# A change to a kernel

A Trainium2 kernel in raw Bass. Each change is traced through the code before it is run; then its result is given, and at the end why.

## The inputs

From the reference program:

~~~python
D_MODEL = 1024
BATCH = 1
SEQ = 512
DEPTH = 1
CHUNK = 64
Q_BLOCK = 128
MEM_LEN = 256
EPS = 1e-6
SSM_WIDTH = D_MODEL
SSM_GROUP = 16
SSM_GROUPS = SSM_WIDTH // SSM_GROUP
SSM_STATE = 64
DT_MIN = 1e-3
DT_MAX = 1e-1
DA_HEADS = 8
DA_HEAD_DIM = D_MODEL // (2 * DA_HEADS)
DA_V_DIM = 2 * DA_HEAD_DIM
DA_QK_WIDTH = DA_HEADS * 2 * DA_HEAD_DIM
DA_WIDTH = DA_HEADS * DA_V_DIM
ROPE_THETA = 10000.0
XA_HEADS = 4
XA_HEAD_DIM = D_MODEL // XA_HEADS
D_FF = 4 * D_MODEL
COL_SSM = SSM_WIDTH
COL_Q = COL_SSM + DA_QK_WIDTH
COL_K = COL_Q + DA_QK_WIDTH
COL_V = COL_K + DA_WIDTH
IN_COLS = COL_V + 2 * D_MODEL
F32 = jnp.float32
DEPTH_2 = 2
N_BRANCH = 4
BRANCH_WIDTH = D_MODEL // N_BRANCH
HEAD_DIM = 64
NSA_HEADS = BRANCH_WIDTH // HEAD_DIM
NSA_CMP_LEN = 32
NSA_CMP_STRIDE = 16
NSA_CMP_HIDDEN = 2 * HEAD_DIM
NSA_SEL_LEN = 64
NSA_N_SEL = 16
NSA_WINDOW = 512
NSA_FORCE_BONUS = 1.0e4
POOL_WINDOWS = (2, 4, 8, 16)
POOL_GROUP = BRANCH_WIDTH // len(POOL_WINDOWS)
CONV_WIDTH = 3
def setup_inputs(seed=0):
    out = dict(first_inputs(seed))
    for name, value in second_inputs(seed + 1).items():
        if name != "x":
            out[name + "_2"] = value
    return out
def setup_inputs(seed=0):
    import zlib
    import numpy as np
    out = dict(_drawn_inputs(seed))
    spreads = {}
    factors = {'b_gate': 8.0,
     'ssm_lambda_re': 64.0,
     'ssm_lambda_im': 26.776,
     'ssm_log_dt': 27.16,
     'ssm_b_re': 38.184,
     'ssm_b_im': 37.8,
     'ssm_c_re': 37.68,
     'ssm_c_im': 37.496,
     'b_glu': 8.0,
     'da_lambda_k2': 2.72,
     'fox_f_bias_2': 34.28,
     'cmp_pos_2': 7.67,
     'cmp_b1_2': 43.005,
     'cmp_b2_2': 25.975,
     'pool_scale_2': 2.956}
    for name, (base, spread) in spreads.items():
        noise = np.random.default_rng([zlib.crc32(name.encode()), seed]).standard_normal(out[name].shape)
        drawn = base * np.exp(spread * noise) if base else spread * noise
        out[name] = __import__('jax').numpy.asarray(drawn.astype(out[name].dtype))
    for name, factor in factors.items():
        out[name] = (out[name] * factor).astype(out[name].dtype)
    return out
~~~

## The kernel

This version passes the check below. Parts that the changes do not touch are left out, as marked.

~~~python
from contextlib import ExitStack
import numpy as np
import concourse.bass as bass
from concourse import mybir
F32 = mybir.dt.float32
F32R = mybir.dt.float32r
ALU = mybir.AluOpType
ACT = mybir.ActivationFunctionType
AX = mybir.AxisListType
P = 128
D = 1024
T = 512
KT = D // P
TT = T // P
MEM = 256
EPS = 1e-6
MASKED = -1e30
HEADS = 8
DH = 64
GROUPS, STATE, GW = 64, 64, 16
PAIRS = GROUPS // 2
PPB = 4
LO, HI = 16, 32
LAM_INIT = 0.8 - 0.6
XH = 4
XD = D // XH
LAYERS = 2
NH = 4
CMP_LEN, CMP_STRIDE = 32, 16
NC = (T - CMP_LEN) // CMP_STRIDE + 1
NBR = 4
Q_U, Q_HEAD, Q_GB = 0, 2, 10
Q_GLU, Q_DA, Q_SSM, Q_MIX = 12, 14, 16, 18
Q_KX, Q_VX, Q_XQ, Q_XO = 20, 22, 24, 26
Q_FF, Q_L2 = 28, 44
FF_ORDER = ((1, 0), (1, 1), (2, 0), (1, 2), (2, 1), (1, 3), (2, 2), (2, 3))
S_H0, S_YSG, S_YA, S_MEMN, S_YS2, S_MG, S_HX, S_OX, S_HF, S_L2 = (KT * i for i in range(10))
S_H, S_OBR, S_ACC, SL = (KT * i for i in range(4))
QL = 19
Q_END = Q_L2 + LAYERS * QL
V_MIX_PRE, V_BGATE, V_SSMD, V_BGLU, V_MIX_POST = 0, 8, 24, 32, 40
V_X_PRE, V_MEM, V_X_POST, V_FF_PRE, V_FF_POST = 48, 56, 64, 72, 80
V_HEADNORM, V_LQ1, V_LK1, V_LQ2, V_LK2, V_FINAL = 88, 89, 90, 91, 92, 93
V_LRE, V_LIM, V_LDT = 101, 133, 165
V_END = 197
L_NORM, L_POOL, L_CONV, L_FBIAS, L_B1, L_B2K = 0, 8, 10, 16, 17, 19
L_END = 20
C_ID, C_CAUSAL, C_CHUNK, C_SWAP = 0, 128, 256, 384
C_CMP = 512
C_VALID = 640
C_FQ, C_FK, C_NFK = 644, 645, 646
C_INV = 648
C_W = 680
C_END = 682
def build(nc, x_in, mem_in, weights, vecs, lvecs, consts, rope1, rope2, b_pad, c_pad,
          cmp_w1, cmp_pos, cmp_w2k, cmp_w2v, cmp_b2v, pool_w, out):
    ctx = ExitStack()
    with ctx:
        place = {"end": 16512}
        def sb(name, cols):
            place[name] = place["end"]
            place["end"] += -(-4 * cols // 32) * 32
            assert place["end"] <= 229344
            return nc.alloc_sbuf_tensor_at(name, [P, cols], F32, offset=place[name])
        def rounded(name, home, first, n, width=T):
            t = nc.alloc_sbuf_tensor_at(name, [P, n * width], F32R, offset=place[home] + 4 * T * first)
            return t[:, :].rearrange("p (k t) -> p k t", k=n, t=width)
        def sem(name):
            return ctx.enter_context(nc.semaphore(name))
        def sems(name, n):
            return [sem(f"{name}{i}") for i in range(n)]
        def blocks(ap, n, width=T):
            return ap.rearrange("p (k t) -> p k t", k=n, t=width)
        X = blocks(sb("residual", KT * T)[:, :], KT)
        H_ = sb("normed", KT * T)
        H = blocks(H_[:, :], KT)
        SLOTS = sb("weight_slots", 4 * KT * P)
        slot = [blocks(SLOTS[:, s * KT * P:(s + 1) * KT * P], KT, P) for s in range(4)]
        U_ = sb("u_region", KT * T)
        U = blocks(U_[:, :], KT)
        R = sb("wide_region", 32 * T)
        RB = blocks(R[:, :], 32)
        R3 = sb("work_region", 16 * T)
        WB = blocks(R3[:, :], 16)
        V_ = sb("v_region", KT * T)
        VB = blocks(V_[:, :], KT)
        TAB = sb("rope_tables", 2 * T)
        COS, SIN = TAB[:, 0:T], TAB[:, T:2 * T]
        EX = blocks(sb("attention_work", 11 * T)[:, :], 11)
        VEC = sb("vectors", V_END)
        LVEC = sb("layer_vectors", L_END)
        CON = sb("constants", C_END)
        SMALL = sb("small", 240)
# ... lines 94 to 96 left out
        HALF = SMALL[:, 20:52]
        HVAR, HR0, HRT, HRS = (SMALL[:, 52 + 32 * i:84 + 32 * i] for i in range(4))
        NMAX, RSUM, RINV = SMALL[:, 180:184], SMALL[:, 184:188], SMALL[:, 188:192]
        LAMP, LAME, NLAM, HN08 = SMALL[:, 192:194], SMALL[:, 194:196], SMALL[:, 196:197], SMALL[:, 197:198]
        ONE_ROW = SMALL[0:1, 200:232]
        bank = [ctx.enter_context(nc.psum_tensor(f"bank{i}", [P, T], F32)) for i in range(8)]
        TMP = [WB[:, i, :] for i in range(4)]
        ROT = [[WB[:, 6 + 2 * d + c, :] for c in range(2)] for d in range(2)]
        SS = [[WB[:, 10 + 2 * d + c, :] for c in range(2)] for d in range(2)]
        PTMP = [WB[:, 14 + c, :] for c in range(2)]
        S5C = R[:, 24 * T:32 * T]
        CT = S5C[:, 0:2048].rearrange("p (n c m) -> p n c m", n=PAIRS, c=2)
        BL = [S5C[:, 2048 + 256 * q:2304 + 256 * q].rearrange("p (c m) -> p c m", c=2) for q in range(PPB)]
        CL = [S5C[:, 3072 + 256 * q:3328 + 256 * q].rearrange("p (c m) -> p c m", c=2) for q in range(PPB)]
        LOT = V_[:, 0:1024].rearrange("p (n c i) -> p n c i", n=PAIRS, c=2)
        HIT = V_[:, 1024:3072].rearrange("p (n c j) -> p n c j", n=PAIRS, c=2)
        PREP = V_[:, 3072:4096].rearrange("p (a n) -> p a n", a=32)
        RADIUS = PREP[:, 0, :]
        def weight_parts(name, home, first):
            return [[rounded(f"{name}_{part}{i}", home, first + 4 * n + 2 * i, KT, P) for i in range(2)]
                    for n, part in enumerate(("hi", "lo"))]
        W_HEADS = weight_parts("head_weight", "wide_region", 8)
        W_MAIN = weight_parts("weight", "attention_work", 0)
        H1_HI, H1_LO = rounded("h1_hi", "normed", 0, 8), rounded("h1_lo", "residual", 0, 8)
        YSG_HI, YSG_LO = rounded("gelu_hi", "wide_region", 24, 8), rounded("gelu_lo", "work_region", 0, 8)
        YA_HI, YA_LO = rounded("ya_hi", "work_region", 8, 8), rounded("ya_lo", "wide_region", 16, 8)
        MEMN_HI, MEMN_LO = rounded("memn_hi", "normed", 0, KT, MEM), rounded("memn_lo", "normed", 4, KT, MEM)
        YS2_HI, YS2_LO = rounded("ys2_hi", "wide_region", 24, 8), rounded("ys2_lo", "u_region", 0, 8)
        MG_HI, MG_LO = rounded("mg_hi", "v_region", 0, 8), rounded("mg_lo", "work_region", 0, 8)
        HX_HI, HX_LO = rounded("hx_hi", "wide_region", 16, 8), rounded("hx_lo", "wide_region", 8, 8)
        OX_HI, OX_LO = rounded("ox_hi", "v_region", 0, 8), rounded("ox_lo", "normed", 0, 8)
        H_HI, H_LO = rounded("h_hi", "v_region", 0, 8), rounded("h_lo", "normed", 0, 8)
        F_HI = [rounded(f"ff_hi{i}", "wide_region", 16 * i + 8, 8) for i in range(2)]
        F_LO = [rounded(f"ff_lo{i}", "wide_region", 16 * i, 8) for i in range(2)]
        OBR_HI, OBR_LO = rounded("obr_hi", "work_region", 0, 8), rounded("obr_lo", "wide_region", 24, 8)
        ACC_HI, ACC_LO = rounded("acc_hi", "v_region", 0, 8), rounded("acc_lo", "u_region", 0, 8)
        QRAW, QSW, KRAW, KSW, QH, KH, VH = (EX[:, i, :] for i in range(7))
        PR = [EX[:, 7, :], EX[:, 8, :]]
        VT_H = WB[:, 5, :]
        PC = WB[:, 4, :]
        PTB = [EX[:, 9, :], EX[:, 10, :]]
        YA = RB[:, 16:24, :]
        YS2 = U
        PAIR = [EX[:, 8, :], EX[:, 9, :]]
        MG = WB[:, 0:8, :]
        SQ = WB[:, 8:16, :]
        MEMRAW, MEMN = blocks(V_[:, 2048:4096], KT, MEM), blocks(H_[:, 2048:4096], KT, MEM)
        MSQ = blocks(V_[:, 0:2048], KT, MEM)
        VT_X = [RB[:, 24, :], RB[:, 25, :]]
        KX, VX = blocks(U_[:, 0:2048], KT, MEM), blocks(U_[:, 2048:4096], 2, D)
        YB = RB[:, 0:8, :]
        HX, QX = RB[:, 8:16, :], RB[:, 24:32, :]
        YF = U
        RELU = [EX[:, 8 + i, :] for i in range(3)]
        APR, APT = [EX[:, 8, :], EX[:, 9, :]], [EX[:, 10, :], WB[:, 15, :]]
        NQ, KS, KW, VSW = WB[:, 0:2, :], WB[:, 2, :], WB[:, 3, :], WB[:, 4, :]
        VT = [RB[:, 6, :], RB[:, 7, :]]
        FQ, FK, FV = WB[:, 5:7, :], WB[:, 7:9, :], WB[:, 9:11, :]
        FCQ, FCK, KCVC = WB[:, 11, :], WB[:, 12, :], WB[:, 13, :]
        CW = R3[:, 14 * T:15 * T]
        G12 = CW[:, 0:64].rearrange("p (t g) -> p t g", t=TT)
        HID, KCR, KC, VC, KCT = CW[:, 64:128], CW[:, 128:128 + NC], CW[:, 160:160 + NC], CW[:, 192:256], CW[:, 256:320]
        RAW, RTMP = RB[:, 8:11, :], RB[:, 11:14, :]
        FZ, FL = RB[:, 14, :], RB[:, 15, :]
        FLAT = R[:, 16 * T:16 * T + CMP_LEN * NC].rearrange("p (l n) -> p l n", l=CMP_LEN)
        LW = R[:, 18 * T:20 * T]
        W2K, W2V, B2V, POS = LW[:, 0:128], LW[:, 128:192], LW[0:1, 192:256], LW[:, 256:288]
        PW = LW[:, 288:544].rearrange("p (b n) -> p b n", b=2)
        PA, PB = R[:, 20 * T:20 * T + 528], R[:, 20 * T + 528:20 * T + 1056]
        CP = R[:, 20 * T + 1056:20 * T + 1570]
        W1 = R[:, 24 * T:32 * T].rearrange("p (l n) -> p l n", l=CMP_LEN)
        PIN, CX, CB, CC = RB[:, 0:2, :], RB[:, 2:4, :], RB[:, 4:6, :], RB[:, 6:8, :]
        OBR = RB[:, 24:32, :]
        ACC = U
        ML = [RB[:, 4 * i:4 * i + 4, :] for i in range(6)] + [WB[:, 8 + 4 * i:12 + 4 * i, :] for i in range(2)]
        w_full, mm_done, evac_done = sems("w_full", 4), sems("mm_done", 4), sems("evac_done", 4)
        x_loaded, consts_in, mem_loaded, rope2_in, out_stored = (
            sem("x_loaded"), sem("consts_in"), sem("mem_loaded"), sem("rope2_in"), sem("out_stored"))
        x_again = sem("x_again")
        const_ready = sem("const_ready")
        hv_ready, hv_turned, v_turned, v_used, g_turned = (
            sem("hv_ready"), sem("hv_turned"), sem("v_turned"), sem("v_used"), sem("g_turned"))
        w_hi, w_lo = sems("w_hi", 4), sems("w_lo", 4)
        t_ready, hi_ready, lo_ready = sem("t_ready"), sem("hi_ready"), sem("lo_ready")
        sq_ready, ms_ready, var_ready = sem("sq_ready"), sem("ms_ready"), sem("var_ready")
        rstd_ready, bc_ready, bc_used = sem("rstd_ready"), sem("bc_ready"), sem("bc_used")
        x_ready = sem("x_ready")
        cl_zero, prep_dt, prep_exp, prep_arg, prep_sin, prep_done = (
            sem("cl_zero"), sem("prep_dt"), sem("prep_exp"), sem("prep_arg"), sem("prep_sin"), sem("prep_done"))
        ct_in = sem("ct_in")
        bl_full = sems("bl_full", PPB)
        bu_ready, bu_used, tab_ready, ss_ready = sem("bu_ready"), sem("bu_used"), sem("tab_ready"), sem("ss_ready")
        cl_ready, y_done, y_used = sem("cl_ready"), sem("y_done"), sem("y_used")
        lam_prod, lam_sum, lam_exp = sem("lam_prod"), sem("lam_sum"), sem("lam_exp")
        rope_done, da_scores, da_max, da_exp = sem("rope_done"), sem("da_scores"), sem("da_max"), sem("da_exp")
        da_probs, da_turned, da_copied, da_pv, da_out = (
            sem("da_probs"), sem("da_turned"), sem("da_copied"), sem("da_pv"), sem("da_out"))
# ... lines 194 to 211 left out
        def bank_free(pe, quad, s):
            if s >= 2:
                pe.wait_ge(evac_done[s - 2], quad + 1)
            elif not (isinstance(quad, int) and quad == 0):
                pe.wait_ge(evac_done[s + 2], quad)
        def gemm(pe, quad, s, hi, lo, width=T, stage=None, part=range(KT), parts=W_MAIN):
            if part[0] == 0:
                pe.wait_ge(w_lo[s], quad + 1)
# ... lines 220 to 228 left out
            if part[-1] == KT - 1:
                mm.then_inc(mm_done[s], 1)
        def turn_values(pe, quad, s, n, src, to, tiles=TT):
            pe.wait_ge(evac_done[s], quad + 1)
            for t in range(tiles):
                mm = pe.transpose(to[:, t * P:(t + 1) * P], src[:, t * P:(t + 1) * P], ident)
            mm.then_inc(v_turned, 1)
        def both(pe, quad, hi, lo, stage, width=T, norm=None):
            for i in range(2):
                for s in range(4):
                    gemm(pe, quad + i, s, hi, lo, width, stage if i == 0 and s == 0 else None)
                    if norm is not None and 4 * i + s:
                        norm_sum_block(pe, norm, 4 * i + s - 1)
            if norm is not None:
                norm_sum_block(pe, norm, KT - 1)
        def weight_hi(act, quad, s, parts=W_MAIN):
            act.wait_ge(w_full[s], 16 * quad + 16)
            if s >= 2:
                act.wait_ge(mm_done[s - 2], quad + 1)
            elif not (isinstance(quad, int) and quad == 0):
                act.wait_ge(mm_done[s + 2], quad)
            act.activation(parts[0][s % 2], slot[s], ACT.Copy).then_inc(w_hi[s], 1)
        def weight_lo(eng, quad, s, parts=W_MAIN):
            eng.wait_ge(w_hi[s], quad + 1)
            eng.tensor_tensor(parts[1][s % 2], slot[s], parts[0][s % 2].bitcast(F32),
                              ALU.subtract).then_inc(w_lo[s], 1)
        def ahead(act, quad, s, parts=W_MAIN):
            if s < 2:
                weight_hi(act, quad, s + 2, parts)
            else:
                weight_hi(act, quad + 1, s - 2, parts)
        def round_hi(act, stage, k, hi, t):
            act.wait_ge(t_ready, stage + (k + 1))
            act.activation(hi, t, ACT.Copy).then_inc(hi_ready, 1)
        def rest_lo(dve, stage, k, lo, t, hi):
            dve.wait_ge(hi_ready, stage + (k + 1))
            dve.tensor_tensor(lo, t, hi.bitcast(F32), ALU.subtract).then_inc(lo_ready, 1)
        def squares(act, src, width=T, to=SQ):
            for k in range(KT):
                act.activation(to[:, k, 0:width], src[:, k, 0:width], ACT.Square).then_inc(sq_ready, 1)
        def squares_of_sum(act, adds):
            for k in range(KT):
                act.wait_ge(x_ready, KT * (adds - 1) + (k + 1))
                act.activation(SQ[:, k, :], X[:, k, :], ACT.Square).then_inc(sq_ready, 1)
        def norm_sum_block(pe, n, k, tiles=TT, squared=SQ):
            if k == 0 and not (isinstance(n, int) and n == 0):
                pe.wait_ge(var_ready, n)
            pe.wait_ge(sq_ready, n * KT + (k + 1))
            for t in range(tiles):
                mm = pe.matmul(bank[6][:, t * KT + k:t * KT + k + 1], squared[:, k, t * P:(t + 1) * P], ones,
                               start=True, stop=True)
            if k == KT - 1:
                mm.then_inc(ms_ready, 1)
        def norm_sums(pe, n, tiles=TT, squared=SQ):
            for k in range(KT):
                norm_sum_block(pe, n, k, tiles, squared)
        def norm_mean(dve, n, tiles=TT):
            dve.wait_ge(ms_ready, n + 1)
            if not (isinstance(n, int) and n == 0):
                dve.wait_ge(rstd_ready, n)
            dve.tensor_reduce(VAR[:, 0:tiles], bank[6][:, 0:tiles * KT].rearrange("p (t k) -> p t k", t=tiles),
                              AX.X, ALU.add)
            dve.drain()
            dve.tensor_scalar(VAR[:, 0:tiles], VAR[:, 0:tiles], 1.0 / D, EPS, ALU.mult,
                              ALU.add).then_inc(var_ready, 1)
        def root(pool, v, r0, rt, rs):
            pool.tensor_tensor(r0, v, HALF[:, 0:v.shape[-1]], ALU.pow)
            pool.drain()
            pool.tensor_tensor(rt, r0, r0, ALU.mult)
            pool.drain()
            pool.tensor_tensor(rt, rt, v, ALU.mult)
            pool.drain()
            pool.tensor_scalar(rt, rt, -0.5, 1.5, ALU.mult, ALU.add)
            pool.drain()
            return pool.tensor_tensor(rs, rt, r0, ALU.mult)
        def norm_root(pool, n, tiles=TT):
            pool.wait_ge(var_ready, n + 1)
            if not (isinstance(n, int) and n == 0):
                pool.wait_ge(bc_ready, n)
            root(pool, VAR[:, 0:tiles], R0[:, 0:tiles], RT[:, 0:tiles],
                 RSTD[:, 0:tiles]).then_inc(rstd_ready, 1)
        def norm_spread(pe, n, tiles=TT):
            pe.wait_ge(rstd_ready, n + 1)
            if not (isinstance(n, int) and n == 0):
                pe.wait_ge(bc_used, n)
            for t in range(tiles):
                mm = pe.matmul(bank[7][:, t * P:(t + 1) * P],
                               RSTD[:, t:t + 1].to_broadcast([P, P]), ident, start=True, stop=True)
            mm.then_inc(bc_ready, 1)
        def norm_apply(dve, n, dst, src, gain, width=T):
            dve.wait_ge(bc_ready, n + 1)
            for k in range(KT):
                op = dve.scalar_tensor_tensor(dst[:, k, 0:width], src[:, k, 0:width], gain[:, k:k + 1],
                                              bank[7][:, 0:width], ALU.mult, ALU.mult)
            op.then_inc(bc_used, 1)
            return op
        def norm_split(dve, n, stage, t, hi, lo, src, gain, width=T):
            dve.wait_ge(bc_ready, n + 1)
            for k in range(KT + 2):
                if k < KT:
                    dve.scalar_tensor_tensor(t[:, k, 0:width], src[:, k, 0:width], gain[:, k:k + 1],
                                             bank[7][:, 0:width], ALU.mult, ALU.mult).then_inc(t_ready, 1)
                if k >= 2:
                    rest_lo(dve, stage, k - 2, lo[:, k - 2, :], t[:, k - 2, :], hi[:, k - 2, :])
            dve.sem_inc(bc_used, 1)
        def residual_add(dve, n, y, gain):
            dve.wait_ge(bc_ready, n + 1)
            for k in range(KT + 1):
                if k < KT:
                    op = dve.scalar_tensor_tensor(y[:, k, :], y[:, k, :], gain[:, k:k + 1], bank[7][:, :],
                                                  ALU.mult, ALU.mult)
                if k == KT - 1:
                    op.then_inc(bc_used, 1)
                if k:
                    dve.tensor_tensor(X[:, k - 1, :], X[:, k - 1, :], y[:, k - 1, :], ALU.add).then_inc(x_ready, 1)
                dve.drain()
        def copy_out(act, quad, s, dst, scale=1.0):
            act.wait_ge(mm_done[s], quad + 1)
            act.activation(dst, bank[s % 2][:, 0:dst.shape[-1]], ACT.Copy, scale=scale).then_inc(evac_done[s], 1)
        def one(ap, i):
            if isinstance(i, int):
                return ap[:, i, :]
            return ap[:, bass.ds(i, 1), :].rearrange("p a t -> p (a t)")
        def column(i):
            return VEC[:, i:i + 1] if isinstance(i, int) else VEC[:, bass.ds(i, 1)]
        def vec(col, n=KT):
            return VEC[:, col:col + n]
        def heads(eng, body):
            with eng.Fori(0, HEADS - 1) as b:
                body(b, False)
            body(HEADS - 1, True)
        STEPS = [(h, j, kind) for h in range(NH) for j in range(TT) for kind in ("cmp", "slc", "win", "fox")]
        NS = len(STEPS)
        FILL = 32
        def filler(i):
            if i >= NS:
                return []
            return [divmod(h, 2) for h in range(2 * i * FILL // NS, 2 * (i + 1) * FILL // NS)]
        block = ctx.enter_context(nc.Block())
        @block.sync
        def _(sp):
            for s in range(4):
                sp.dma_start(slot[s], weights[s]).then_inc(w_full[s], 16)
            with sp.Fori(1, Q_END) as quad:
                for s in range(4):
                    src = sp.snap(quad * 4 + s)
                    need = sp.snap(quad + 0)
                    sp.wait_ge(w_lo[s], need)
                    sp.dma_start(slot[s], weights[bass.ds(src, 1)].rearrange("a p k n -> (a p) k n")).then_inc(w_full[s], 16)
            sp.wait_ge(bc_used, 10)
            sp.dma_start(out, H).then_inc(out_stored, 16)
            sp.wait_ge(out_stored, 16)
        @block.tensor
        def _(pe):
            pe.wait_ge(const_ready, 1)
            norm_sums(pe, 0)
            pe.wait_ge(lam_prod, 1)
            for c in range(2):
                mm = pe.matmul(bank[5][:, c:c + 1], LAMP[:, c:c + 1].to_broadcast([P, P]), ones, start=True, stop=True)
            mm.then_inc(lam_sum, 1)
            norm_spread(pe, 0)
            for quad in range(Q_U, Q_HEAD + 1):
                for s in range(4):
                    gemm(pe, quad, s, H1_HI, H1_LO, T, S_H0 if quad == 0 and s == 0 else None, parts=W_HEADS)
            def head_values(hd, src=VT_H):
                pe.wait_ge(hv_ready, hd + 1)
                for t in range(TT):
                    mm = pe.transpose(bank[1][:, t * P:(t + 1) * P], src[:, t * P:(t + 1) * P], ident)
                mm.then_inc(hv_turned, 1)
# ... lines 398 to 401 left out
            def da_score(b, j, c):
                m = 8 * b + 2 * j + c
                if j == 0 and c == 0:
                    pe.wait_ge(rope_done, b + 1)
                pe.wait_ge(da_exp, m + 1)
                rows = slice(DH * c, DH * c + DH)
                pe.matmul(bank[5][:, 0:(j + 1) * P], QH[rows, j * P:(j + 1) * P], KH[rows, 0:(j + 1) * P],
                          start=True, stop=False)
                pe.matmul(bank[5][:, j * P:(j + 1) * P], ident, CON[:, C_CHUNK:C_CHUNK + P],
                          start=False, stop=True).then_inc(da_scores, 1)
            def da_turn(b, j):
                pe.wait_ge(da_probs, 4 * b + j + 1)
                pe.wait_ge(da_copied, 4 * b + j + 1)
                for t in range(j + 1):
                    mm = pe.transpose(bank[6][:, t * P:(t + 1) * P], PC[:, t * P:(t + 1) * P], ident)
                mm.then_inc(da_turned, 1)
            def da_values(b, j):
                if j == 0:
                    pe.wait_ge(da_out, b + 1)
                    pe.wait_ge(evac_done[3], b + (Q_HEAD + 1))
                pe.wait_ge(da_copied, 4 * b + j + 2)
                for t in range(j + 1):
                    mm = pe.matmul(bank[7][:, j * P:(j + 1) * P], VH[:, t * P:(t + 1) * P],
                                   PTB[j % 2][:, t * P:(t + 1) * P], start=(t == 0), stop=(t == j))
                mm.then_inc(da_pv, 1)
            def s5_in(b, q):
                pe.wait_ge(bl_full[q], 16 * b + 16)
                pe.wait_ge(bu_used, 4 * b + q + 1)
                for c in range(2):
                    mm = pe.matmul(bank[2 + c][:, :], BL[q][:, c, :], one(U, b), start=True, stop=True)
                mm.then_inc(bu_ready, 1)
            def s5_out(b, q):
                pe.wait_ge(ss_ready, 4 * b + q + 3)
                pe.wait_ge(cl_ready, 4 * b + q + 1)
                if q == 0:
                    pe.wait_ge(y_used, b + 1)
                for c in range(2):
                    mm = pe.matmul(bank[4][:, :], CL[q][:, c, :], SS[q % 2][c], start=(q == 0 and c == 0),
                                   stop=(q == PPB - 1 and c == 1))
                mm.then_inc(y_done, 1)
# ... lines 442 to 515 left out
            def xa_score(i):
                h, j = divmod(i, TT)
                if i >= 2:
                    pe.wait_ge(xa_exp, i - 1)
                for k in range(2):
                    mm = pe.matmul(bank[2 + i % 2][:, 0:MEM], QX[:, 2 * h + k, j * P:(j + 1) * P],
                                   KX[:, 2 * h + k, :], start=(k == 0), stop=(k == 1))
                mm.then_inc(xa_scores, 1)
            def xa_turn(i):
                pe.wait_ge(xa_probs, i + 1)
                if i >= 2:
                    pe.wait_ge(xa_copied, i - 1)
                for k in range(2):
                    mm = pe.transpose(bank[4 + i % 2][:, k * P:(k + 1) * P], APR[i % 2][:, k * P:(k + 1) * P], ident)
                mm.then_inc(xa_turned, 1)
            def xa_values(i):
                h, j = divmod(i, TT)
                if j == 0 and h >= 1:
                    pe.wait_ge(lo_ready, S_OX + 2 * h)
                pe.wait_ge(xa_copied, i + 1)
                for e in range(2):
                    for k in range(2):
                        mm = pe.matmul(bank[6 + e][:, j * P:(j + 1) * P],
                                       VX[:, k, h * XD + e * P:h * XD + (e + 1) * P],
                                       APT[i % 2][:, k * P:(k + 1) * P], start=(k == 0), stop=(k == 1))
                mm.then_inc(xa_pv, 1)
# ... lines 542 to 651 left out
                def turn(i):
                    h, j, kind = STEPS[i]
                    pe.wait_ge(at_probs, L * NS + (i + 1))
                    pe.wait_ge(at_copied, L * NS + (i + 1))
                    to = bank[4 + i % 2]
                    if kind == "cmp":
                        mm = pe.transpose(to[0:NC, 0:P], APR[i % 2][:, 0:NC], ident)
                    else:
                        for t in range(j + 1):
                            mm = pe.transpose(to[:, t * P:(t + 1) * P], APR[i % 2][:, t * P:(t + 1) * P], ident)
                    mm.then_inc(at_turned, 1)
# ... lines 663 to 704 left out
                            pe.matmul(to, w_h[:, k, :], OBR_HI[:, k, :], start=(k == 2 * i), stop=False)
                            pe.matmul(to, w_h[:, k, :], OBR_LO[:, k, :], start=False, stop=False)
                            mm = pe.matmul(to, w_l[:, k, :], OBR_HI[:, k, :], start=False,
                                           stop=(k == 2 * i + 1))
                    mm.then_inc(mm_done[s], 1)
                both(pe, q0 + 17, ACC_HI, ACC_LO, SL * L + (S_L2 + S_ACC), norm=L + 8)
            norm_spread(pe, 9)
        @block.scalar
        def _(act):
            act.dma_start(X, x_in).then_inc(x_loaded, 16)
            act.dma_start(VEC[:, :], vecs).then_inc(consts_in, 16)
            act.dma_start(CON[:, :], consts).then_inc(consts_in, 16)
            act.dma_start(TAB[:, :], rope1).then_inc(consts_in, 16)
            act.sem_inc(da_exp, 1)
            act.sem_inc(da_copied, 1)
            act.sem_inc(da_out, 1)
            act.sem_inc(at_exp, 2)
            act.sem_inc(at_copied, 2)
            act.sem_inc(at_out, 2)
            act.wait_ge(x_loaded, 16)
            squares(act, X)
            weight_hi(act, Q_U, 0, W_HEADS)
            weight_hi(act, Q_U, 1, W_HEADS)
            act.wait_ge(consts_in, 48)
            act.activation(PREP[:, 1, :], vec(V_LDT, PAIRS), ACT.Exp).then_inc(prep_dt, 1)
            act.wait_ge(lam_sum, 1)
            act.activation(LAME, bank[5][:, 0:2], ACT.Exp).then_inc(lam_exp, 1)
            for k in range(KT):
                round_hi(act, S_H0, k, H1_HI[:, k, :], X[:, k, :])
            for blk in range(KT):
# ... lines 735 to 742 left out
            def gate_b(blk):
                s = blk % 4
                act.wait_ge(mm_done[s], Q_GB + blk // 4 + 1)
                act.activation(RB[:, 8 + blk, :], bank[s % 2][:, :], ACT.Identity,
                               bias=column(V_BGATE + 8 + blk)).then_inc(evac_done[s], 1)
            def head_evac(hd, s):
                if s < 3:
# ... lines 750 to 761 left out
                elif s == 2:
                    act.activation(one(RB, hd), bank[0][:, :], ACT.Identity,
                                   bias=column(hd + V_BGATE)).then_inc(evac_done[s], 1)
                else:
                    act.wait_ge(hv_turned, hd + 1)
                    act.activation(VH, bank[1][:, :], ACT.Copy).then_inc(evac_done[s], 1)
            def head_values(hd, dst=VT_H):
                ahead(act, hd + Q_HEAD, 3, W_HEADS)
                act.wait_ge(mm_done[3], hd + (Q_HEAD + 1))
                act.activation(dst, bank[1][:, :], ACT.Copy).then_inc(hv_ready, 1)
            for s in range(4):
                if s == 3:
# ... lines 774 to 777 left out
            def da_exponent(b, j, c):
                act.wait_ge(da_max, 8 * b + 2 * j + c + 1)
                at = 2 * (j % 2) + c
                act.activation(PR[c][:, 0:(j + 1) * P], bank[5][:, 0:(j + 1) * P], ACT.Exp,
                               bias=NMAX[:, at:at + 1], accum_out=RSUM[:, at:at + 1]).then_inc(da_exp, 1)
            def da_copy(b, j):
                act.wait_ge(da_turned, 4 * b + j + 2)
                act.wait_ge(da_pv, 4 * b + j + 1)
                act.activation(PTB[j % 2][:, 0:(j + 1) * P], bank[6][:, 0:(j + 1) * P], ACT.Copy).then_inc(da_copied, 1)
# ... lines 787 to 826 left out
            gate_b(3)
            act.wait_ge(mem_loaded, 16)
            squares(act, MEMRAW, MEM, MSQ)
            for blk in range(4, KT):
# ... lines 831 to 833 left out
            for blk in range(KT):
# ... lines 835 to 845 left out
                act.activation(PAIR[blk % 2], bank[s % 2][:, :], ACT.Sigmoid,
                               bias=column(V_BGLU + blk)).then_inc(evac_done[s], 1)
                if blk >= 4:
                    act.activation(R[:, 4 * s * T:4 * (s + 1) * T], R[:, 4 * s * T:4 * (s + 1) * T],
# ... lines 850 to 854 left out
            for blk in range(KT + 1):
                if blk < KT:
                    ahead(act, Q_SSM + blk // 4, blk % 4)
                if blk:
                    round_hi(act, S_MG, blk - 1, MG_HI[:, blk - 1, :], MG[:, blk - 1, :])
            def store_values(n, src, dst):
                act.wait_ge(v_turned, n + 1)
                act.activation(dst, src, ACT.Copy).then_inc(v_used, 1)
            def store_and_square(quad, s, blk):
                ahead(act, quad, s)
                act.wait_ge(mm_done[s], quad + 1)
                act.activation(SQ[:, blk, :], bank[s % 2][:, :], ACT.Square).then_inc(sq_ready, 1)
                act.activation(YB[:, blk, :], bank[s % 2][:, :], ACT.Copy).then_inc(evac_done[s], 1)
            for blk in range(KT):
# ... lines 869 to 888 left out
            def xa_exponent(i):
                act.wait_ge(xa_max, i + 1)
                if i >= 2:
                    act.wait_ge(xa_turned, i - 1)
                at = i % 2
                act.activation(APR[at][:, 0:MEM], bank[2 + at][:, 0:MEM], ACT.Exp, bias=NMAX[:, at:at + 1],
                               accum_out=RSUM[:, at:at + 1]).then_inc(xa_exp, 1)
            def xa_copy(i):
                act.wait_ge(xa_turned, i + 1)
                if i >= 2:
                    act.wait_ge(xa_pv, i - 1)
                act.activation(APT[i % 2][:, 0:MEM], bank[4 + i % 2][:, 0:MEM], ACT.Copy).then_inc(xa_copied, 1)
            def xa_round(h):
                act.wait_ge(xa_pv, TT * (h + 1))
                for e in range(2):
                    act.activation(OX_HI[:, 2 * h + e, :], bank[6 + e][:, :], ACT.Copy).then_inc(hi_ready, 1)
# ... lines 905 to 918 left out
            def ff_block(c, quad, i, s):
                ahead(act, quad, s)
                act.wait_ge(ff_lo, 4 * i + (KT * c + s + 1))
                act.wait_ge(mm_done[s], quad + 1)
                act.activation(RELU[s % 2], bank[s % 2][:, :], ACT.Relu).then_inc(evac_done[s], 1)
                act.drain()
                act.activation(one(F_HI[c % 2], 4 * i + s), RELU[s % 2], ACT.Square).then_inc(ff_hi, 1)
            for step, (which, c) in enumerate(FF_ORDER[:-1]):
                with act.Fori(0, 2) as i:
# ... lines 928 to 933 left out
            for blk in range(KT):
# ... lines 935 to 937 left out
                act.wait_ge(evac_done[s], quad + 1)
                act.activation(SQ[:, blk, :], YF[:, blk, :], ACT.Square).then_inc(sq_ready, 1)
            act.wait_ge(ms_ready, 7)
            squares_of_sum(act, 3)
            with act.Fori(0, LAYERS) as L:
# ... lines 943 to 947 left out
                for k in range(KT):
                    round_hi(act, stages + S_H, k, H_HI[:, k, :], H[:, k, :])
                def store(quad, s, dst, scale=1.0):
                    ahead(act, quad, s)
                    copy_out(act, quad, s, dst, scale)
# ... lines 953 to 998 left out
                def exponent(i):
                    h, j, kind = STEPS[i]
                    width = NC if kind == "cmp" else (j + 1) * P
                    act.wait_ge(at_max, L * NS + (i + 1))
                    act.wait_ge(at_turned, L * NS + (i + 1))
                    at = i % 2
                    act.activation(APR[at][:, 0:width], bank[2 + at][:, 0:width], ACT.Exp, bias=NMAX[:, at:at + 1],
                                   accum_out=RSUM[:, at:at + 1]).then_inc(at_exp, 1)
                def turned_copy(i):
                    h, j, kind = STEPS[i]
                    act.wait_ge(at_turned, L * NS + (i + 3))
                    act.wait_ge(at_pv, L * NS + (i + 1))
                    if kind == "cmp":
                        act.activation(APT[i % 2][0:NC, 0:P], bank[4 + i % 2][0:NC, 0:P], ACT.Copy).then_inc(at_copied, 1)
                    else:
                        width = (j + 1) * P
                        act.activation(APT[i % 2][:, 0:width], bank[4 + i % 2][:, 0:width], ACT.Copy).then_inc(at_copied, 1)
                def head_out(h):
                    rows = slice(64 * (h % 2), 64 * (h % 2) + 64)
                    act.wait_ge(at_pv, L * NS + (16 * (h + 1) + 2))
                    act.activation(OBR[rows, h // 2, :], bank[6][rows, :], ACT.Copy).then_inc(at_out, 1)
                    act.activation(OBR[rows, 6 + h // 2, :], bank[7][rows, :], ACT.Copy).then_inc(at_out, 1)
# ... lines 1021 to 1051 left out
                for blk in range(KT):
# ... lines 1053 to 1055 left out
                    act.wait_ge(evac_done[s], quad + 1)
                    act.activation(SQ[:, blk, :], X[:, blk, :], ACT.Square).then_inc(sq_ready, 1)
        @block.vector
        def _(dve):
# ... lines 1060 to 1066 left out
            dve.sem_inc(ff_lo, 2)
            dve.wait_ge(consts_in, 48)
            dve.sem_inc(const_ready, 1)
            norm_mean(dve, 0)
            dve.tensor_tensor(LAMP[:, 0:1], vec(V_LQ1, 1), vec(V_LK1, 1), ALU.mult)
            dve.tensor_tensor(LAMP[:, 1:2], vec(V_LQ2, 1), vec(V_LK2, 1), ALU.mult).then_inc(lam_prod, 1)
            dve.tensor_scalar(HN08, vec(V_HEADNORM, 1), 1.0 - LAM_INIT, None, ALU.mult)
            norm_split(dve, 0, S_H0, X, H1_HI, H1_LO, X, vec(V_MIX_PRE))
# ... lines 1075 to 1078 left out
            DT, RE, ARG, ARGC, SN, CS = (PREP[:, i, :] for i in range(1, 7))
            A, B, C, E, F, G, I, J = (PREP[:, i, :] for i in range(8, 16))
            lre, lim = vec(V_LRE, PAIRS), vec(V_LIM, PAIRS)
            def seq(*ops):
                for op in ops:
                    op()
                dve.drain()
            def tt(o, a, b, op):
                return lambda: dve.tensor_tensor(o, a, b, op)
            def ts(o, a, x, y, op0, op1=None):
                if op1 is None:
                    return lambda: dve.tensor_scalar(o, a, x, None, op0)
                return lambda: dve.tensor_scalar(o, a, x, y, op0, op1)
            def stt(o, a, x, b, op0, op1):
                return lambda: dve.scalar_tensor_tensor(o, a, x, b, op0, op1)
# ... lines 1094 to 1141 left out
            def da_row_max(b, j, c):
                dve.wait_ge(da_scores, 8 * b + 2 * j + c + 1)
                at = 2 * (j % 2) + c
                dve.tensor_reduce(NMAX[:, at:at + 1], bank[5][:, 0:(j + 1) * P], AX.X, ALU.max,
                                  negate=True).then_inc(da_max, 1)
            def da_combine(b, j):
                dve.wait_ge(da_exp, 8 * b + 2 * j + 3)
                o, w = 2 * (j % 2), (j + 1) * P
                dve.reciprocal(RINV[:, 0:2], RSUM[:, o:o + 2])
                dve.drain()
                dve.tensor_scalar(PR[0][:, 0:w], PR[0][:, 0:w], RINV[:, 0:1], None, ALU.mult)
                dve.tensor_scalar(PR[1][:, 0:w], PR[1][:, 0:w], RINV[:, 1:2], NLAM, ALU.mult, ALU.mult)
                dve.drain()
                dve.wait_ge(da_turned, 4 * b + j + 1)
                dve.tensor_tensor(PC[:, 0:w], PR[0][:, 0:w], PR[1][:, 0:w], ALU.add).then_inc(da_probs, 1)
            def s5_scan(b, q):
                n = 4 * b + q
                cs, sn = ROT[q % 2]
                rad = PREP[:, 0, n:n + 1] if isinstance(b, int) else PREP[:, 0, bass.ds(n, 1)]
                dve.wait_ge(tab_ready, n + 1)
                dve.wait_ge(bu_ready, n + 1)
                dve.tensor_tensor(TMP[0], bank[2][:, :], cs, ALU.mult)
                dve.tensor_tensor(TMP[1], bank[3][:, :], sn, ALU.mult)
                dve.tensor_tensor(TMP[2], bank[3][:, :], cs, ALU.mult)
                dve.tensor_tensor(TMP[3], bank[2][:, :], sn, ALU.mult).then_inc(bu_used, 1)
                dve.drain()
                dve.tensor_tensor(TMP[0], TMP[0], TMP[1], ALU.add)
                dve.tensor_tensor(TMP[2], TMP[2], TMP[3], ALU.subtract)
                dve.drain()
                dve.tensor_tensor_scan(TMP[1], rad.to_broadcast([P, T]), TMP[0], 0.0, ALU.mult, ALU.add)
                dve.tensor_tensor_scan(TMP[3], rad.to_broadcast([P, T]), TMP[2], 0.0, ALU.mult, ALU.add)
                dve.drain()
            def s5_turn_back(b, q):
                n = 4 * b + q
                cs, sn = ROT[q % 2]
                re, im = SS[q % 2]
                dve.wait_ge(y_done, n + 3)
                dve.tensor_tensor(re, TMP[1], cs, ALU.mult)
                dve.tensor_tensor(TMP[0], TMP[3], sn, ALU.mult)
                dve.tensor_tensor(im, TMP[3], cs, ALU.mult)
                dve.tensor_tensor(TMP[2], TMP[1], sn, ALU.mult)
                dve.drain()
                dve.tensor_tensor(re, re, TMP[0], ALU.subtract)
                dve.tensor_tensor(im, im, TMP[2], ALU.add).then_inc(ss_ready, 1)
            def head_body(b, last):
                for q in range(PPB):
                    da_row_max(b, q, 0)
                    s5_scan(b, q)
                    da_row_max(b, q, 1)
                    s5_turn_back(b, q)
                    if not last and q < 2:
                        weight_lo(dve, b + (Q_HEAD + 1), q + 2, W_HEADS)
                    da_combine(b, q)
                dve.wait_ge(y_done, 4 * b + 8)
                dve.scalar_tensor_tensor(one(U, b), one(U, b), column(b + V_SSMD), bank[4][:, :],
                                         ALU.mult, ALU.add).then_inc(y_used, 1)
# ... lines 1198 to 1206 left out
            def glu(blk):
                s = blk % 4
                dve.wait_ge(evac_done[s], Q_GLU + blk // 4 + 1)
                dve.tensor_tensor(U[:, blk, :], PAIR[blk % 2], U[:, blk, :], ALU.mult).then_inc(ys_ready, 1)
# ... lines 1211 to 1240 left out
            norm_mean(dve, 2)
            dve.wait_ge(x_again, 16)
            for s in range(4):
                dve.wait_ge(evac_done[s], Q_MIX + 2)
# ... lines 1245 to 1247 left out
            def xa_rest(h):
                for e in range(2):
                    rest_lo(dve, S_OX, 2 * h + e, OX_LO[:, 2 * h + e, :], bank[6 + e][:, :], OX_HI[:, 2 * h + e, :])
# ... lines 1251 to 1294 left out
            with dve.Fori(0, LAYERS) as L:
# ... lines 1296 to 1311 left out
                dve.wait_ge(sw_ready, L + 1)
                dve.wait_ge(rope2_in, 16)
                for i in range(3):
                    dve.tensor_tensor(RTMP[:, i, :], RAW[:, i, :], COS, ALU.mult)
# ... lines 1316 to 1438 left out
                        rest_lo(dve, stages + S_ACC, ob - 1, ACC_LO[:, ob - 1, :], ACC[:, ob - 1, :], ACC_HI[:, ob - 1, :])
                for blk in range(KT):
                    s = blk % 4
                    dve.wait_ge(mm_done[s], q0 + (18 + blk // 4))
                    op = dve.tensor_tensor(X[:, blk, :], X[:, blk, :], bank[s % 2][:, :], ALU.add)
                    op.then_inc(evac_done[s], 1)
                dve.drain()
                dve.sem_inc(x_ready, KT)
            norm_mean(dve, 9)
            norm_apply(dve, 9, H, X, vec(V_FINAL))
        @block.gpsimd
        def _(pool):
            pool.dma_start(CT, c_pad).then_inc(ct_in, 16)
            for q in range(PPB):
                pool.dma_start(BL[q], b_pad[q]).then_inc(bl_full[q], 16)
            for q in range(PPB):
                op = pool.memset(CL[q], 0.0)
            pool.drain()
            pool.sem_inc(cl_zero, 1)
# ... lines 1458 to 1472 left out
                def part(tab, c):
                    if isinstance(b, int):
                        return tab[:, n, c, :]
                    return tab[:, bass.ds(n, 1), c, :].rearrange("p a i -> p (a i)")
# ... lines 1477 to 1488 left out
            def rope_products(hd):
                for s in range(2):
                    pool.wait_ge(evac_done[s], hd + (Q_HEAD + 1))
                for raw, swapped in ((QRAW, QSW), (KRAW, KSW)):
                    pool.tensor_tensor(raw, raw, COS, ALU.mult)
                    pool.tensor_tensor(swapped, swapped, SIN, ALU.mult)
            def rope_sums(hd):
                pool.drain()
                if not isinstance(hd, int):
                    pool.wait_ge(da_scores, 8 * hd)
                pool.tensor_tensor(QH, QRAW, QSW, ALU.add)
                pool.tensor_tensor(KH, KRAW, KSW, ALU.add).then_inc(rope_done, 1)
            def next_input(b, q):
                pool.wait_ge(bu_ready, 4 * b + q + 1)
                src = b_pad[4 * b + q + 4] if isinstance(b, int) else \
                    b_pad[bass.ds(4 * b + q + 4, 1)].rearrange("a p c m -> (a p) c m")
                pool.dma_start(BL[q], src).then_inc(bl_full[q], 16)
            def head_body(b, last):
                table(b, 1)
# ... lines 1508 to 1528 left out
            pool.wait_ge(ss_ready, PAIRS + 2)
            pool.dma_start(MEMRAW, mem_in).then_inc(mem_loaded, 16)
            pool.wait_ge(da_scores, 8 * HEADS)
            pool.dma_start(TAB[:, :], rope2).then_inc(rope2_in, 16)
            pool.wait_ge(da_pv, 4 * HEADS + 2)
            weight_lo(pool, Q_GB, 2)
# ... lines 1535 to 1544 left out
            for s in range(4):
                pool.wait_ge(mm_done[s], Q_GLU)
            pool.dma_start(X, x_in).then_inc(x_again, 16)
            weight_lo(pool, Q_GLU, 2)
            weight_lo(pool, Q_GLU, 3)
            def weights_lo(first, last):
                with pool.Fori(first, last) as quad:
                    for s in range(4):
                        weight_lo(pool, quad, s)
            def root_within(quad, *norms):
                for s in range(2):
                    weight_lo(pool, quad, s)
                for n in norms:
                    norm_root(pool, n)
                for s in (2, 3):
                    weight_lo(pool, quad, s)
# ... lines 1561 to 1568 left out
            with pool.Fori(0, LAYERS) as L:
# ... lines 1570 to 1572 left out
                def layer(ap):
                    return ap[bass.ds(L, 1)].rearrange("a p n -> (a p) n")
                pool.wait_ge(x_ready, L * KT + 3 * KT)
                pool.dma_start(LVEC[:, :], layer(lvecs)).then_inc(lvec_in, 16)
                for dst, src in ((W2K, cmp_w2k), (W2V, cmp_w2v), (B2V, cmp_b2v), (POS, cmp_pos), (LW[:, 288:544], pool_w)):
                    pool.dma_start(dst, layer(src)).then_inc(lw_in, 16)
                pool.dma_start(R[:, 24 * T:32 * T], layer(cmp_w1)).then_inc(w1_in, 16)
                norm_root(pool, L + 7)
# ... lines 1581 to 1587 left out
def tables():
    f = np.float32
    def angles(theta, half, dim):
        inv = (f(theta) ** (-np.arange(half, dtype=f) * f(2.0) / f(dim))).astype(f)
        return (np.arange(T, dtype=f)[None, :] * inv[:, None]).astype(f)
    a1 = angles(10000.0, DH // 2, DH)
    cos1, sin1 = np.cos(a1).astype(f), np.sin(a1).astype(f)
    rope1 = np.concatenate([np.tile(cos1, (4, 1)), np.concatenate([-sin1, sin1] * 2, 0)], 1)
# ... lines 1596 to 1599 left out
    rope2 = np.concatenate([np.tile(c, (2, 1)), np.tile(s, (2, 1))], 1)
# ... lines 1601 to 1624 left out
def stream(w):
    k, n = w.shape
    return w.reshape(k // P, P, n // P, P).transpose(2, 1, 0, 3)
def by_partition(v):
    return v.reshape(-1, P).T
def kernel(x, mem, norm_mix_pre, w_in, b_gate, ssm_lambda_re, ssm_lambda_im, ssm_log_dt,
# ... lines 1631 to 1719 left out
    args = {k: nc.dram_tensor(k, v.shape, mybir.dt.from_np(v.dtype), kind="ExternalInput").ap()
            for k, v in arrays.items()}
    out = nc.dram_tensor("out", (P, KT, T), F32, kind="ExternalOutput").ap()
# ... lines 1723 to 1727 left out
~~~

## The check

Each version is built for the chip and then run in the instruction-level simulator with its race detector on. The run must end, and the outputs must be finite and agree with the reference within bounds. A version can fail by a data race, a semaphore race, a deadlock, NaN or inf, wrong values, a read of memory that it has not written, or a refusal by the build. The simulator fills memory that was never written with NaN and refuses most reads of bytes that still belong to an earlier tile.

## Change 1, to the kernel above

~~~diff
--- before.py
+++ after.py
@@ -170,9 +170,10 @@
         ACC = U
         ML = [RB[:, 4 * i:4 * i + 4, :] for i in range(6)] + [WB[:, 8 + 4 * i:12 + 4 * i, :] for i in range(2)]
         w_full, mm_done, evac_done = sems("w_full", 4), sems("mm_done", 4), sems("evac_done", 4)
-        x_loaded, consts_in, mem_loaded, rope2_in, out_stored = (
-            sem("x_loaded"), sem("consts_in"), sem("mem_loaded"), sem("rope2_in"), sem("out_stored"))
-        x_again = sem("x_again")
+        x_loaded = sems("x_loaded", 4)
+        consts_in, mem_loaded, rope2_in, out_stored = (
+            sem("consts_in"), sem("mem_loaded"), sem("rope2_in"), sem("out_stored"))
+        x_again, out_ready = sem("x_again"), sem("out_ready")
         const_ready = sem("const_ready")
         hv_ready, hv_turned, v_turned, v_used, g_turned = (
             sem("hv_ready"), sem("hv_turned"), sem("v_turned"), sem("v_used"), sem("g_turned"))
@@ -315,13 +316,6 @@
                 mm = pe.matmul(bank[7][:, t * P:(t + 1) * P],
                                RSTD[:, t:t + 1].to_broadcast([P, P]), ident, start=True, stop=True)
             mm.then_inc(bc_ready, 1)
-        def norm_apply(dve, n, dst, src, gain, width=T):
-            dve.wait_ge(bc_ready, n + 1)
-            for k in range(KT):
-                op = dve.scalar_tensor_tensor(dst[:, k, 0:width], src[:, k, 0:width], gain[:, k:k + 1],
-                                              bank[7][:, 0:width], ALU.mult, ALU.mult)
-            op.then_inc(bc_used, 1)
-            return op
         def norm_split(dve, n, stage, t, hi, lo, src, gain, width=T):
             dve.wait_ge(bc_ready, n + 1)
             for k in range(KT + 2):
@@ -367,6 +361,8 @@
         block = ctx.enter_context(nc.Block())
         @block.sync
         def _(sp):
+            for c in (1, 3):
+                sp.dma_start(X[:, 2 * c:2 * c + 2, :], x_in[:, 2 * c:2 * c + 2, :]).then_inc(x_loaded[c], 16)
             for s in range(4):
                 sp.dma_start(slot[s], weights[s]).then_inc(w_full[s], 16)
             with sp.Fori(1, Q_END) as quad:
@@ -375,9 +371,10 @@
                     need = sp.snap(quad + 0)
                     sp.wait_ge(w_lo[s], need)
                     sp.dma_start(slot[s], weights[bass.ds(src, 1)].rearrange("a p k n -> (a p) k n")).then_inc(w_full[s], 16)
-            sp.wait_ge(bc_used, 10)
-            sp.dma_start(out, H).then_inc(out_stored, 16)
-            sp.wait_ge(out_stored, 16)
+            for k in range(0, KT, 2):
+                sp.wait_ge(out_ready, k + 2)
+                sp.dma_start(out[:, k:k + 2, :], H[:, k:k + 2, :]).then_inc(out_stored, 16)
+            sp.wait_ge(out_stored, 16 * KT // 2)
         @block.tensor
         def _(pe):
             pe.wait_ge(const_ready, 1)
@@ -711,7 +708,8 @@
             norm_spread(pe, 9)
         @block.scalar
         def _(act):
-            act.dma_start(X, x_in).then_inc(x_loaded, 16)
+            for c in (0, 2):
+                act.dma_start(X[:, 2 * c:2 * c + 2, :], x_in[:, 2 * c:2 * c + 2, :]).then_inc(x_loaded[c], 16)
             act.dma_start(VEC[:, :], vecs).then_inc(consts_in, 16)
             act.dma_start(CON[:, :], consts).then_inc(consts_in, 16)
             act.dma_start(TAB[:, :], rope1).then_inc(consts_in, 16)
@@ -721,8 +719,9 @@
             act.sem_inc(at_exp, 2)
             act.sem_inc(at_copied, 2)
             act.sem_inc(at_out, 2)
-            act.wait_ge(x_loaded, 16)
-            squares(act, X)
+            for k in range(KT):
+                act.wait_ge(x_loaded[k // 2], 16)
+                act.activation(SQ[:, k, :], X[:, k, :], ACT.Square).then_inc(sq_ready, 1)
             weight_hi(act, Q_U, 0, W_HEADS)
             weight_hi(act, Q_U, 1, W_HEADS)
             act.wait_ge(consts_in, 48)
@@ -1149,11 +1148,11 @@
                 o, w = 2 * (j % 2), (j + 1) * P
                 dve.reciprocal(RINV[:, 0:2], RSUM[:, o:o + 2])
                 dve.drain()
-                dve.tensor_scalar(PR[0][:, 0:w], PR[0][:, 0:w], RINV[:, 0:1], None, ALU.mult)
                 dve.tensor_scalar(PR[1][:, 0:w], PR[1][:, 0:w], RINV[:, 1:2], NLAM, ALU.mult, ALU.mult)
                 dve.drain()
                 dve.wait_ge(da_turned, 4 * b + j + 1)
-                dve.tensor_tensor(PC[:, 0:w], PR[0][:, 0:w], PR[1][:, 0:w], ALU.add).then_inc(da_probs, 1)
+                dve.scalar_tensor_tensor(PC[:, 0:w], PR[0][:, 0:w], RINV[:, 0:1], PR[1][:, 0:w],
+                                         ALU.mult, ALU.add).then_inc(da_probs, 1)
             def s5_scan(b, q):
                 n = 4 * b + q
                 cs, sn = ROT[q % 2]
@@ -1445,7 +1444,10 @@
                 dve.drain()
                 dve.sem_inc(x_ready, KT)
             norm_mean(dve, 9)
-            norm_apply(dve, 9, H, X, vec(V_FINAL))
+            dve.wait_ge(bc_ready, 10)
+            for k in range(KT):
+                dve.scalar_tensor_tensor(H[:, k, :], X[:, k, :], column(V_FINAL + k), bank[7][:, :],
+                                         ALU.mult, ALU.mult).then_inc(out_ready, 1)
         @block.gpsimd
         def _(pool):
             pool.dma_start(CT, c_pad).then_inc(ct_in, 16)
~~~

### Trace

1. The hunks, in order.
 - Semaphores: `x_loaded` becomes a list of four, and `out_ready` is new.
 - The helper `norm_apply` goes.
 - Sync head: chunks c = 1, 3 of X are loaded, with `x_loaded[c]`.
 - Sync tail: one store of H after `bc_used` 10 becomes four stores after `out_ready`, with `out_stored` waited to `16 * KT // 2`.
 - Scalar head: chunks 0, 2 of X are loaded, and the squares wait per chunk.
 - `da_combine`: the scaling of `PR[0]` is folded into the write of `PC`, and reads `RINV[:, 0:1]` there.
 - Vector tail: the final norm is written inline, with `out_ready` per block and no `bc_used`.

2. Does the X load cover every byte? Chunk c takes `X[:, 2 * c:2 * c + 2, :]`: c=0 blocks 0-1, c=1 blocks 2-3, c=2 blocks 4-5, c=3 blocks 6-7. The old `act.dma_start(X, x_in)` and the kept Pool load pair `x_in` with X, which is [P, 8, 512]; with `x_in` of that shape too, the same slice on the DRAM side has shape [128, 2, 512]. The partitions are dim 0 on the SBUF side and each run is 4096 contiguous bytes. All 32 KiB of the row arrive, each block once.

3. Can a square read a chunk before it lands? The loop waits `x_loaded[k // 2]` for 16: k=0 and 1 on semaphore 0, k=3 on 1, k=7 on 3. Each semaphore belongs to one DMA, so 16 can only mean that DMA's full count. The Trainium skill's DMA page warns that two DMAs in flight on one semaphore can fill each other's count; here none share. The order between the two issuing queues is therefore irrelevant.

4. Do other readers of X depend on the old single semaphore? `norm_split(dve, 0, S_H0, X, ...)` overwrites X after `bc_ready` 1. That comes from `norm_spread`, after `rstd_ready`, `var_ready` and `ms_ready`. `ms_ready` follows `sq_ready` 8, and the eighth square follows all four load waits on Scalar. The Vector writes into X and into `h1_lo` over the residual region thus come after all four loads. `round_hi` on Scalar follows the same waits and `t_ready`. No printed line still uses `x_loaded` as a single object; left-out lines cannot be checked for it.

5. Does putting two loads ahead of the weights on the sync queue block anything? The sync engine issues both without a wait, then issues `weights[0..3]`. `w_full[s]` keeps its own counts: 16 first, then 16 per quad. `weight_hi` waits `16 * quad + 16`, unchanged. No cycle is added.

6. `da_combine`, first trip b=0, j=0: `da_exp` is waited to 3, which is one seeded increment plus both exponents, so `PR[0]`, `PR[1]` and `RSUM[:, 0:2]` are written. `reciprocal` writes `RINV[:, 0:2]`, then `drain()`. `PR[1]` is scaled in place, then a second `drain()`. The new `scalar_tensor_tensor` reads `PR[0]`, `RINV[:, 0:1]` and scaled `PR[1]`. Is any of these stale? The Trainium skill's Vector page says the automatic pipeline flush does not make a same-engine read-after-write safe, but here explicit `dve.drain()` calls stand between each producer and this reader. `RINV` has both drains ahead of it.

7. Are the values equal? The old result was PR0·r0 + PR1·r1·NLAM. The new one computes (PR0·r0) + (PR1·r1·NLAM), by `ALU.mult` then `ALU.add` in that argument order, as `norm_split` and the U update use the call. The scalar is [P, 1] in float32. All tensors are in SBUF from partition 0, so the different-quadrant hazard does not arise. The output `PC` lies in WB block 4, apart from EX blocks 7 and 8.

8. Does the later read of `RINV` meet a rewrite? The next `reciprocal` is in `da_combine(b, j+1)`. Between them lie `da_row_max`, `s5_scan` with several drains, and `s5_turn_back` with another. For j=3 the next is b+1, j=0, with the same bodies between. The read is finished long before.

9. Does `PR[0]` get overwritten while `PC` is computed? Scalar writes it for j+1, c=0 after `da_max` from `da_row_max(b, q + 1, 0)`, which Vector issues after `da_combine(b, q)`. Vector is a strict FIFO, and the engine-attached increment fires on completion of the later reduction. The removed `tensor_tensor` read `PR[0]` at that very position, so the last read has not moved later. Middle trip b=3, j=2: `da_combine` waits `da_exp` 31, and the next `da_max` needed is 8·3+6+1 = 31, produced only by the following row maximum.

10. The last head, b=7, j=3: EX block 7 is also the upper half of the second low part of `W_MAIN` (blocks 6-7). Pool first waits `pool.wait_ge(da_pv, 4 * HEADS + 2)`, which is 34. A `da_copied` wait precedes the values, `da_turned` precedes the copy, and `da_probs` precedes the turn. `da_probs` is attached to the new operation, so its read of `PR[0]` is complete first. The `PC` overwrite is still held by `da_turned` 4b+j+1. The seeding of `da_turned` and `da_pv` is left out and unchanged.

11. Final norm: `bc_ready` 10 is the tenth `norm_spread` (n=9), the same threshold as `n + 1` before. `column(V_FINAL + k)` with an int gives `VEC[:, 93 + k:94 + k]`, columns 93 to 100, the same as `gain[:, k:k + 1]`. Each of eight operations writes its own block of H and increments `out_ready`, reaching 8. X is ready, since the layer loop ends with `dve.drain()` and `norm_mean` follows.

12. Stores: k=0 waits 2, k=2 waits 4, k=4 waits 6, k=6 waits 8. Increments come from Vector alone, in order, at completion, so `out_ready` ≥ k+2 means blocks k and k+1 are written. Later Vector writes touch only other blocks. The four stores add 64 to `out_stored`, and the wait is 16·8//2 = 64, so only full completion of all four meets it. The shared count is safe because no intermediate value is used.

13. Who still needs the dropped tenth `bc_used`? `norm_spread(pe, 9)` waits `bc_used` 9, supplied by earlier norms. The wait for 10 was the sync one and is removed with it. The deleted helper's only printed call was the removed final one. Calls inside left-out lines cannot be seen.

14. Does overwriting H early hurt a reader of the normed region, such as `H_LO` matmuls? `bc_ready` 10 is incremented by the tensor engine after the layer loop, and its matmuls complete in order, so those reads are over. The four extra semaphores are a small growth; the total cannot be formed from the printed lines.

15. Weighing: no fault was found. The riskiest new access is the late read of `PR[0]` with `RINV[:, 0:1]` in the fused operation; the two `dve.drain()` lines and `.then_inc(da_probs, 1)` on it close it. The split output is closed by `sp.wait_ge(out_ready, k + 2)`. The forecast is a pass, with small doubt left for unseen uses of `x_loaded` or `norm_apply`.

Verdict before the run: it passes the check (chance of passing: 94 in 100).

### Result

The version passed the check.

## Why change 1 passed

A near version failed with a semaphore race:

~~~text
SemaphoreRace: Activation (I-7561) waits for semaphore $112 x_loaded >= 16, which can be met by Activation (I-7547) (incremented it to 16) and also by Activation (I-7550) (incremented it to 64): on hardware the wait may pass after either.
~~~

From that version to this one:

~~~diff
--- before.py
+++ after.py
@@ -171,7 +171,8 @@
         ML = [RB[:, 4 * i:4 * i + 4, :] for i in range(6)] + [WB[:, 8 + 4 * i:12 + 4 * i, :] for i in range(2)]
         w_full, mm_done, evac_done = sems("w_full", 4), sems("mm_done", 4), sems("evac_done", 4)
-        x_loaded, consts_in, mem_loaded, rope2_in, out_stored = (
-            sem("x_loaded"), sem("consts_in"), sem("mem_loaded"), sem("rope2_in"), sem("out_stored"))
-        x_again, x_odd, out_ready = sem("x_again"), sem("x_odd"), sem("out_ready")
+        x_loaded = sems("x_loaded", 4)
+        consts_in, mem_loaded, rope2_in, out_stored = (
+            sem("consts_in"), sem("mem_loaded"), sem("rope2_in"), sem("out_stored"))
+        x_again, out_ready = sem("x_again"), sem("out_ready")
         const_ready = sem("const_ready")
         hv_ready, hv_turned, v_turned, v_used, g_turned = (
@@ -361,6 +362,6 @@
         @block.sync
         def _(sp):
-            for k in range(1, KT, 2):
-                sp.dma_start(X[:, k, :], x_in[:, k, :]).then_inc(x_odd, 16)
+            for c in (1, 3):
+                sp.dma_start(X[:, 2 * c:2 * c + 2, :], x_in[:, 2 * c:2 * c + 2, :]).then_inc(x_loaded[c], 16)
             for s in range(4):
                 sp.dma_start(slot[s], weights[s]).then_inc(w_full[s], 16)
@@ -708,6 +709,6 @@
         @block.scalar
         def _(act):
-            for k in range(0, KT, 2):
-                act.dma_start(X[:, k, :], x_in[:, k, :]).then_inc(x_loaded, 16)
+            for c in (0, 2):
+                act.dma_start(X[:, 2 * c:2 * c + 2, :], x_in[:, 2 * c:2 * c + 2, :]).then_inc(x_loaded[c], 16)
             act.dma_start(VEC[:, :], vecs).then_inc(consts_in, 16)
             act.dma_start(CON[:, :], consts).then_inc(consts_in, 16)
@@ -720,5 +721,5 @@
             act.sem_inc(at_out, 2)
             for k in range(KT):
-                act.wait_ge((x_loaded, x_odd)[k % 2], 16 * (k // 2) + 16)
+                act.wait_ge(x_loaded[k // 2], 16)
                 act.activation(SQ[:, k, :], X[:, k, :], ACT.Square).then_inc(sq_ready, 1)
             weight_hi(act, Q_U, 0, W_HEADS)
~~~

The easiest place to break was the split input load: four DMAs of X are in flight, and each square must know that its own blocks have landed. `x_loaded = sems("x_loaded", 4)` gives each chunk one semaphore with one DMA, so `act.wait_ge(x_loaded[k // 2], 16)` can be met only by that chunk's full count.

The near version put the four even-block loads on one `x_loaded` and waited for `16 * (k // 2) + 16`. Its message says that the wait for 16 can be met by I-7547, which "incremented it to 16", or by I-7550, which "incremented it to 64". The even-block loads on Scalar are the printed increments of that semaphore, so a count of 16 does not say which blocks landed. `x_odd` had the same form; the message does not name it, and its fault is likely but not run on its own.

The rule comes from the message and the Trainium skill's DMA page: engines finish independently, so DMAs in flight on one semaphore can fill each other's count. The four stores may share `out_stored` because its only printed wait asks for the total, 16·8//2 = 64. The stores themselves are held by `out_ready`, which Vector alone increments, once per finished block.

On a chip. No chip run of this version is shown, and a pass in the simulator leaves that open.

The trace in hindsight. Step 3 decided it: one DMA per semaphore, tested with k = 0, 1, 3 and 7. Step 2 is false in "All 32 KiB of the row arrive": four chunks of 2·512·4 = 4096 bytes make 16384 bytes, or 16 KiB per partition, which is also 8·512·4; the coverage it argues for still holds. Step 15 names the `PR[0]` read as riskiest, while the near version broke at the loads that step 3 had closed. Steps 4 and 13 left unseen uses of `x_loaded` and `norm_apply` open, and the pass settles these for the build and simulator. Step 10 rested on unseen seeding of `da_turned` and `da_pv`, and step 14 could not total the semaphores.

To carry over. When one DMA is split into several in flight, check that any wait below the total count uses a semaphore whose other increments are each ordered after that wait or after the increments that it counts; a shared semaphore is sound when the wait asks for the total of all of them.
